# A change to a kernel

A Trainium2 kernel in raw Bass. Each change is traced through the code before it is run; then its result is given, and at the end why.

## The inputs

From the reference program:

~~~python
D_MODEL = 1024
BATCH = 1
SEQ = 512
DEPTH = 1
CHUNK = 64
MAX_STREAM_CHUNKS = 64
POOL_WINDOWS = (2, 4, 8, 16)
POOL_GROUPS = len(POOL_WINDOWS)
D_POOL = D_MODEL // 2
POOL_GW = D_POOL // POOL_GROUPS
D_CONV = D_MODEL // 2
CONV_WIDTH = 31
N_HEADS = 8
QK_NOPE = 64
QK_ROPE = 32
V_HEAD = 64
Q_LORA = 384
KV_LORA = 256
ROPE_THETA = 10000.0
Q_BLOCK = 128
N_BRANCH = 3
OFF_CONV = D_POOL
OFF_Q = OFF_CONV + 2 * D_CONV
OFF_KV = OFF_Q + Q_LORA
OFF_KR = OFF_KV + KV_LORA
OFF_GATE = OFF_KR + QK_ROPE
D_IN = OFF_GATE + N_BRANCH * D_MODEL
IN_SPLITS = (OFF_CONV, OFF_Q, OFF_KV, OFF_KR, OFF_GATE)
N_EXPERTS = 16
N_GROUPS = 4
EXPERTS_PER_GROUP = N_EXPERTS // N_GROUPS
TOPK_GROUPS = 1
TOP_K = 2
D_EXPERT = 512
MOE_BLOCK = 128
D_PLE = 256
DEEPNORM_ALPHA = (2 * DEPTH) ** 0.25
DEEPNORM_BETA = (8 * DEPTH) ** -0.25
LN_EPS = 1e-5
RMS_EPS = 1e-6
DEPTH_2 = 2
N_EVEN = (DEPTH_2 + 1) // 2
N_ODD = DEPTH_2 // 2
ALPHA = (2 * DEPTH_2) ** 0.25
BETA = (8 * DEPTH_2) ** -0.25
def setup_inputs(seed=0):
    out = dict(first_inputs(seed))
    for name, value in second_inputs(seed + 1).items():
        if name != "x":
            out[name + "_2"] = value
    return out
def setup_inputs(seed=0):
    import zlib
    import numpy as np
    out = dict(_drawn_inputs(seed))
    spreads = {}
    factors = {'conv_ln_b': 3.173,
     'q_norm_g': 5.097,
     'kv_norm_g': 4.255,
     'ssm_conv_b_2': 8.0,
     'ssm_d_2': 3.714,
     'ssm_norm_g_2': 8.0,
     'ffn_conv_b_2': 8.0}
    for name, (base, spread) in spreads.items():
        noise = np.random.default_rng([zlib.crc32(name.encode()), seed]).standard_normal(out[name].shape)
        drawn = base * np.exp(spread * noise) if base else spread * noise
        out[name] = jnp.asarray(drawn.astype(out[name].dtype))
    for name, factor in factors.items():
        out[name] = (out[name] * factor).astype(out[name].dtype)
    return out
~~~

## The kernel

This version passes the check below. Parts that the changes do not touch are left out, as marked.

~~~python
from contextlib import ExitStack
import numpy as np
import concourse.bass as bass
from concourse import mybir
F32 = mybir.dt.float32
I32 = mybir.dt.int32
ALU = mybir.AluOpType
ACT = mybir.ActivationFunctionType
AX = mybir.AxisListType
P = 128
S = 512
D = 1024
C8 = D // P
NT = S // P
# ... lines 15 to 31 left out
NEG = -1e30
TWO_PI = 2.0 * np.pi
MAGIC = 1.5 * 2.0 ** 23
STAGES = [("in", 19, 5), ("uq", 3, 8), ("uk", 1, 4), ("uv", 1, 0), ("att", 0, 4 * HEADS1),
          ("branch", 24, 0), ("wout", 12, 12), ("pg", 6, 6), ("ple", 4, 16),
# ... lines 37 to 43 stand in the diff
def starts(rows, k):
    out, at = {}, 0
    for row in rows:
        out[row[0]] = at
        at += row[k]
    return out, at
SLAB0, NSLABS = starts(STAGES, 1)
# ... lines 51 to 56 stand in the diff
       ("ssm_norm_g", 8), ("ffn_conv0", 132), ("ffn_conv1", 132), ("ffn_b0", 44), ("ffn_b1", 44),
       ("lnm0_g", 8), ("lnm0_b", 8), ("lnm1_g", 8), ("lnm1_b", 8), ("lnf0_g", 8), ("lnf0_b", 8),
       ("lnf1_g", 8), ("lnf1_b", 8), ("dt_bias", 1), ("a_log", 1), ("b_f", 1), ("router_bias", 16),
       ("router", 128), ("w_dt", 128), ("w_f", 128), ("pool_w", 512)]
PAR0, NPAR = starts(PAR, 1)
CST = [("mean_d", 128), ("ln_eps", 1), ("rms_eps", 1), ("zero", 1), ("one", 1),
       ("ident", 128), ("ones", 128), ("mean_p", 128), ("mask_fox", 128), ("mask_mla", 128), ("mask_ssd", 128), ("invcnt", 64),
# ... lines 64 to 66 left out
NFIRST = CST0["ident"]
# ... lines 68 to 71 left out
MOE = dict(XG=0, XST=2048, YO=4096, SGB=6144, ACTB=6656, ACTT=7168, PG=7680, XTK=11776, SEL=15872, MT=17920,
           YG=22016, PLE=31712)
# ... lines 74 to 78 left out
class Count:
    def __init__(self, sem):
        self.sem, self.n, self.i, self.per = sem, 0, None, 0
    def inc(self, ins):
        ins.then_inc(self.sem, 1)
        self.n += 1
    def now(self, back=0):
        return self.n - back if self.i is None else self.i * self.per + (self.n - self.first * self.per - back)
    def enter(self, i, per, first=0):
        self.i, self.per, self.base, self.first = i, per, self.n, first
# ... lines 89 to 95 left out
def build(nc, w_stream, x, p, positions, par, cst, sel16, x_tok, y_slots, out):
    with ExitStack() as ctx:
        def sb(name, cols, dt=F32):
            return ctx.enter_context(nc.sbuf_tensor(name, [P, cols], dt))
        def sem(name):
            return ctx.enter_context(nc.semaphore(name))
        ring = sb("ring", NS * SLAB * P)
        Xt, Rt, SQt = sb("X", C8 * S), sb("R", C8 * S), sb("SQ", C8 * S)
        X, R, SQ = (t[:, :].rearrange("p (c s) -> p c s", s=S) for t in (Xt, Rt, SQt))
# ... lines 105 to 109 left out
        bank = [ctx.enter_context(nc.psum_tensor(f"bank{i}", [P, S], F32)) for i in range(8)]
        slab_full = [sem(f"slab_full{i}") for i in range(NS)]
        slab_used = sem("slab_used")
        e_full, e_used = [sem(f"e_full{i}") for i in range(ES)], sem("e_used")
        e_mfull, e_afull, x_index, pool_waited = (
            sem(n) for n in ("e_mfull", "e_afull", "x_index", "pool_waited"))
        e_mout, e_aout = [sem(f"e_mout{i}") for i in range(4)], [sem(f"e_aout{i}") for i in range(4)]
        m_full, a_full = sem("m_full"), sem("a_full")
        m_out = [sem(f"m_out{i}") for i in range(4)]
        a_out = [sem(f"a_out{i}") for i in range(4)]
        constants_loaded, first_loaded, warm = sem("constants_loaded"), sem("first_loaded"), sem("warm")
        x_loaded = [sem(f"x_loaded{n}") for n in range(len(X_PARTS))]
        loaded, p_loaded, sel_loaded = sem("loaded"), sem("p_loaded"), sem("sel_loaded")
        dve_step, act_step = sem("dve_step"), sem("act_step")
        ln_centred, ln_rstd, ln_scaled = sem("ln_centred"), sem("ln_rstd"), sem("ln_scaled")
        ln_squared, ln_done = sem("ln_squared"), sem("ln_done")
        r_centred, r_squared, r_sums, r_mean2, r_var, r_std, r_scaled, x_done = (
            sem(n) for n in ("r_centred", "r_squared", "r_sums", "r_mean2", "r_var", "r_std", "r_scaled", "x_done"))
        conv_in, pads_zero, pool_mixed, rope_q, k_rope, k_rope_in = (
            sem("conv_in"), sem("pads_zero"), sem("pool_mixed"), sem("rope_q"), sem("k_rope"), sem("k_rope_in"))
        att_q, att_v, att_masked, att_max, att_rs, att_prob = (
            sem(n) for n in ("att_q", "att_v", "att_masked", "att_max", "att_rs", "att_prob"))
        merged = sem("merged")
        b_full = [sem(f"b_full{n}") for n in range(2)]
        b_prod, b_copy, b_sum, b_out, b_weights, b_inputs = (
            sem(n) for n in ("b_prod", "b_copy", "b_sum", "b_out", "b_weights", "b_inputs"))
        routed, xtok_sent, slots_known, experts_known, slots_split, table_known = (
            sem(n) for n in ("routed", "xtok_sent", "slots_known", "experts_known", "slots_split", "table_known"))
        tok_sum, y_filled, gate_done, r_early, in_gate = (
            sem(n) for n in ("tok_sum", "y_filled", "gate_done", "r_early", "in_gate"))
        half_summed, half_centred, half_squared, half_squares, half_scaled, half_done = (
            sem(n) for n in ("half_summed", "half_centred", "half_squared", "half_squares", "half_scaled", "half_done"))
        xg_loaded, yo_sent = [sem(f"xg_loaded{n}") for n in range(2)], [sem(f"yo_sent{n}") for n in range(2)]
        yg_loaded = [sem(f"yg_loaded{n}") for n in range(2 * NT)]
        sc_in, sc_y, xbc_conv, xbc_done, dt_e, dt_ln, a_neg, dt_ready = (
            sem(n) for n in ("sc_in", "sc_y", "xbc_conv", "xbc_done", "dt_e", "dt_ln", "a_neg", "dt_ready"))
        ssd_dx, ssd_prev, ssd_l, ssd_e, ssd_m, ssd_d, ssd_u, dte = (
            sem(n) for n in ("ssd_dx", "ssd_prev", "ssd_l", "ssd_e", "ssd_m", "ssd_d", "ssd_u", "dte"))
        ffn_conv, ffn_g, ffn_silu = sem("ffn_conv"), sem("ffn_g"), sem("ffn_silu")
        st_prod, st_copy, st_sum, st_out, st_weights, st_inputs = (
# ... lines 150 to 156 stand in the diff
            return part[:, base:base + 1] if i is None else part[:, bass.ds(i * per + base, 1)]
        def pmat(name, k, w):
            return part[:, PAR0[name] + k * w:PAR0[name] + (k + 1) * w]
        def cm(name, w=P, rows=slice(0, P)):
            return cstt[rows, CST0[name]:CST0[name] + w]
        def ar(at, n, w=S, rows=slice(0, P)):
            return arena[rows, at:at + n * w].rearrange("p (c s) -> p c s", s=w)
        ident, ones, mean_p, mean_d = cm("ident"), cm("ones"), cm("mean_p"), cm("mean_d")
# ... lines 165 to 174 left out
        SGB, ACTB, ACTT = (arena[:, _o[n]:_o[n] + S] for n in ("SGB", "ACTB", "ACTT"))
        PG, XTK, YG, MT = ar(_o["PG"], 8), ar(_o["XTK"], 4, D), ar(_o["YG"], 2 * NT, D), ar(_o["MT"], 4, D)
# ... lines 177 to 200 left out
        def down_tile(b, last=False):
            return 4 * b + (2 if last else 4)
# ... lines 203 to 208 left out
        def down_slab(b, last=False):
            return 12 * b + (8 if last else 16)
# ... lines 211 to 215 left out
        ZS, XBC, BT, CBS = ar(_s["ZS"], 8), ar(_s["XBC"], 12), ar(_s["BT"], 2), ar(_s["CB"], 2)
# ... lines 217 to 219 left out
        DT, DTE, ACS, TK = (arena[:, _s[n]:_s[n] + S] for n in ("DTV", "DTE", "ACS", "TK"))
# ... lines 221 to 225 left out
        H = S // 2
# ... lines 227 to 256 left out
        STAGE_SLABS = {"in": (SLAB0["in"] + 5, 2), "gates": (SLAB0["branch"], 2), **{n: (SLAB0[n], 2) for n in ("s_in", "up0", "down0", "fqk", "up1", "down1")}}
# ... lines 258 to 309 left out
        RNORM = {name: dict(index=n, first=T0[stage] + {"sout": 4, "down0": -4, "down1": -4}.get(stage, 0), alpha=alpha)
                 for n, (name, stage, alpha) in enumerate((
                     ("ln1", "wout", ALPHA1), ("lnm0", "sout", ALPHA2), ("lnf0", "down0", ALPHA2),
                     ("lnm1", "fout", ALPHA2), ("lnf1", "down1", ALPHA2)))}
        DOWN_OF = {"lnf0": "down0", "lnf1": "down1"}
        HALF = (slice(0, H), slice(H, S))
# ... lines 316 to 318 left out
        def r_tile(name, m, h):
            return RNORM[name]["first"] + (m if m < 4 else m + 4 * h)
        def r_square(name, m, h):
            return 12 * RNORM[name]["index"] + (m if m < 4 else m + 4 * h) + 1
        def done(name, h, k):
            if name in RNORM:
                return x_done, 16 * RNORM[name]["index"] + 8 * h + k + 1
            return half_done, 16 * LN[name]["index"] + 8 * h + k + 1
# ... lines 327 to 332 left out
            return T0["ple"] + (m if m < 4 else 4 + 6 * h + PLE_HALF[h].index((0, m)))
        def pairs(v, j, h):
            return v[:, 2 * j:2 * j + 2, HALF[h]]
        def twice(v):
            return v.rearrange("p (o s) -> p o s", o=1).to_broadcast([P, 2, H])
# ... lines 338 to 343 stand in the diff
        def m_ready(eng, t, i=None, per=0):
            eng.wait_ge(m_full, lin(i, per, t + 1))
        def a_ready(eng, t, i=None, per=0):
            eng.wait_ge(a_full, lin(i, per, t + 1))
        def m_read(eng, t, i=None, per=0):
            eng.wait_ge(m_out[t % 4], lin(i, per // 4, t // 4 + 1))
        def a_read(eng, t, i=None, per=0):
            eng.wait_ge(a_out[t % 4], lin(i, per // 4, t // 4 + 1))
# ... lines 352 to 363 left out
        def abank(t):
            return bank[4 + t % 4]
        @block.sync
        def _(sp):
            for n, (h, k0, k1) in enumerate(X_PARTS):
                sp.dma_start(X[:, k0:k1, HALF[h]], x[k0 * P:k1 * P, HALF[h]].rearrange("(c p) s -> p c s", p=P))\
# ... lines 370 to 381 left out
            def run(first, last, back):
                rounds = (last - first) // NS
                with sp.Fori(0, rounds) as i:
                    for slab in range(first, first + NS):
                        load(slab, i * NS + (slab - back), i, NS)
                for slab in range(first + rounds * NS, last):
# ... lines 388 to 394 left out
            sp.wait_ge(a_full, A0["att"] + 4 * HEADS1)
            for r in range(12):
                if r - 2 in BPLAIN:
                    sp.wait_ge(a_full, proj_tile(2 * (r - 2) + 1) + 1)
# ... lines 399 to 431 left out
            for h in range(2):
                for k in range(C8):
                    sp.wait_ge(*done("lnf1", h, k))
                    sp.dma_start(out[k * P:(k + 1) * P, HALF[h]], X[:, k, HALF[h]]).then_inc(out_done, 16)
            sp.wait_ge(out_done, 2 * 16 * C8)
        @block.tensor
        def _(pe):
# ... lines 439 to 476 left out
            def stats(name, waits=(), between=None):
# ... lines 478 to 481 left out
                if n["ln"]:
# ... lines 483 to 487 left out
                    mm.then_inc(a_full, 1)
# ... lines 489 to 497 left out
                mm.then_inc(a_full, 1)
            def provisional_mean(name):
# ... lines 500 to 505 left out
                pe.matmul(abank(t)[:, :], mean_p, R[:, 0], start=True, stop=True).then_inc(a_full, 1)
            def half_mean(name, h):
# ... lines 508 to 520 left out
                mm.then_inc(a_full, 1)
            def half_mean_square(name, h):
# ... lines 523 to 531 left out
                mm.then_inc(a_full, 1)
            def r_stats(name, h):
# ... lines 534 to 540 left out
                pe.matmul(abank(t)[:, 0:H], mean_d, R[:, 7, HALF[h]], start=False, stop=True).then_inc(a_full, 1)
                pe.wait_ge(r_squared, r_square(name, 7, h))
                pe.matmul(abank(t + 1)[:, 0:H], mean_d, square_of(7)[:, HALF[h]], start=False, stop=True)\
                    .then_inc(a_full, 1)
# ... lines 545 to 563 left out
            def four_by_halves(t0, name, between):
                n0 = st["n"]
                for h in range(2):
                    for j in range(4):
# ... lines 568 to 572 left out
                        for k in range(C8):
                            if j == 0:
                                pe.wait_ge(*done(name, h, k))
# ... lines 576 to 585 left out
            def attention(name, first, second, third=None, fourth=None):
# ... lines 587 to 597 left out
                def transposes(h, i=None):
                    pe.wait_ge(att_prob, lin(i, 8, 4 * (a["h0"] + h + 1)))
                    for n, blocks in enumerate((((0, 0), (1, 0), (2, 0), (3, 0)), ((1, 1), (2, 1), (3, 1)),
# ... lines 601 to 603 left out
                        for m, (q, k) in enumerate(blocks):
                            tr = pe.transpose(abank(t)[:, m * P:(m + 1) * P],
                                              a["PR"][:, 4 * (h % 2) + q, k * P:(k + 1) * P], ident)
                        tr.then_inc(a_full, 1)
                def values(h, i=None):
# ... lines 609 to 612 left out
                    for n, blocks in enumerate((((0, 0, 0), (1, 1, 512)),
# ... lines 614 to 620 left out
                        mm.then_inc(a_full, 1)
# ... lines 622 to 645 left out
            def products_of(stage, norm, between=None):
# ... lines 647 to 665 left out
                def eight_products():
                    for h in range(2):
                        for n in range(4):
# ... lines 669 to 674 left out
                            for k in range(C8):
                                if n == 0:
                                    pe.wait_ge(*done(norm, h, k))
# ... lines 678 to 697 left out
                def product(p, out, w, v, start, used=0, normed=False, between=None):
                    for n, k in enumerate(chunk_pairs(p)):
                        if normed:
                            pe.wait_ge(*done(norm, 0, 2 * k))
# ... lines 702 to 790 left out
            def latent_values():
                for t in range(NT):
                    a_read(pe, A0["uv"] + t - 4)
                for k in range(2):
                    w = weights(4)
                    for t in range(NT):
                        mm = pe.matmul(abank(A0["uv"] + t)[:, :], CKV[:, k, t * P:(t + 1) * P], w,
                                       start=(k == 0), stop=(k == 1))
                        signal(mm, a_full if k == 1 else None)
            def pool_mixes():
                for g in range(4):
# ... lines 802 to 804 left out
                    pe.matmul(abank(t)[:, :], pmat("pool_w", g, P), UP[:, g, 16:16 + S], start=True, stop=True)\
                        .then_inc(a_full, 1)
# ... lines 807 to 809 left out
            def projection(n):
# ... lines 811 to 818 left out
                mm.then_inc(a_full, 1)
# ... lines 820 to 822 left out
            def branch_product(p, q):
# ... lines 824 to 835 left out
                def inputs(o, part):
                    return lambda k: v[:, k, o, HALF[part]]
                if q == 1:
                    if p == 0:
                        for n in range(4):
                            a_read(pe, A0["att"] + 4 * HEADS1 - 4 + n)
                        for out in (b, c):
                            pe.matmul(out, ident, cstt[:, 0:H], start=True, stop=True)
# ... lines 844 to 873 left out
                              None if p in (0, 8) else lambda q: branch_product(p - 1, q))
                st["n"] += 2
                if p == 7:
                    pe.wait_ge(b_out, 4 * branch_number(6) + 3)
                    stats("convln", [(merged, 1)], lambda: projections(7))
# ... lines 879 to 912 stand in the diff
                a_read(pe, t - 4)
                for q in range(NT):
                    for r in range(q + 1):
                        pe.matmul(abank(t)[:, 16 * q:16 * q + 16], cm("before") if r == q else ones,
                                  KIN[:, 16 * r:16 * r + 16], start=(r == 0), stop=(r == q))
# ... lines 918 to 920 left out
                mm.then_inc(a_full, 1)
            def slot_table():
                t = A0["slots"]
# ... lines 924 to 927 left out
                mm.then_inc(a_full, 1)
            four_by_halves(T0["pg"], "ln1", {(0, 0): stats_and_route, (0, 3): route_on, (1, 0): count,
# ... lines 930 to 942 left out
            def x_transposes(b, i=None):
                pe.wait_ge(xg_loaded[b % 2], lin(i, 16, 16 * (b // 2 + 1)))
                for n in range(3):
# ... lines 946 to 948 left out
                    for j in range(3 * n, min(3 * n + 3, C8)):
                        tr = pe.transpose(abank(t)[:, (j - 3 * n) * P:(j - 3 * n + 1) * P],
                                          XG[:, b % 2, j * P:(j + 1) * P], ident)
                    tr.then_inc(e_afull, 1)
            def act_transposes(b, i=None):
# ... lines 954 to 956 left out
                for j in range(4):
                    tr = pe.transpose(abank(t)[:, j * P:(j + 1) * P], ACTB[:, j * P:(j + 1) * P], ident)
                tr.then_inc(e_afull, 1)
            def up(b, half, i=None):
                if half == 0:
                    for n in range(3):
                        ea_read(pe, xt_tile(b) + n, i)
                wide(gate_tile(b) + half, [XST[:, C8 * (b % 2) + k] for k in range(C8)], up_slab(b) + 4 * half, i)
            def down(b, i=None, last=False):
                ea_read(pe, actt_tile(b), i)
                for half in range(2):
                    wide(down_tile(b, last) + half, [ACTT[:, k * P:(k + 1) * P] for k in range(4)],
                         down_slab(b, last) + 2 * half, i)
            def block_of_slots(b, i=None):
                up(b, 0, i)
                act_transposes(b - 1, i)
                x_transposes(b + 1, i)
                up(b, 1, i)
# ... lines 975 to 981 stand in the diff
            tile(pg_tile(4), Xr)
            tile(pg_tile(5), Xr, within=(5, first_transposes))
            for m in (2, 3, 4):
                m_read(pe, pg_tile(m))
            up(0, 0)
# ... lines 987 to 1002 left out
            def ple_half(h, between={}):
                n0 = st["n"]
                for j, (gate, m) in enumerate(PLE_HALF[h]):
# ... lines 1006 to 1011 left out
                    for k, v in enumerate(chunks):
                        at = ((slab % NS) * SLAB + block + k) * P
                        mm = pe.matmul(mbank(t)[:, 0:H], ring[:, at:at + P], v[:, HALF[h]],
# ... lines 1015 to 1021 left out
            def token_transposes(h):
                pe.wait_ge(tok_sum, 2 * h + 2)
                for j in range(4):
                    t = A0[f"mout{h}"] + j
                    a_read(pe, t - 4)
                    for n in range(4):
                        k, q = 2 * j + n // 2, 2 * h + n % 2
                        tr = pe.transpose(abank(t)[:, n * P:(n + 1) * P], MT[:, q, k * P:(k + 1) * P], ident)
                    tr.then_inc(a_full, 1)
# ... lines 1031 to 1035 left out
            def sixteen_rows(name, w):
                t = A0[name]
                a_read(pe, t - 4)
                for k in range(C8):
                    r = 64 * (k % 2)
                    mm = pe.matmul(abank(t)[r:r + 16, :], pmat(w, k, 16), X[:, k], start=(k < 2), stop=(k >= C8 - 2))
                mm.then_inc(a_full, 1)
# ... lines 1043 to 1045 left out
            def sout_first(count):
                for at in range(first_done[0], first_done[0] + count):
# ... lines 1048 to 1055 left out
                first_done[0] += count
# ... lines 1057 to 1067 left out
            for n, src in enumerate((ACS, DT, DTE)):
                for c in range(NT):
                    tr = pe.transpose(abank(t)[:, 64 * n + 16 * c:64 * n + 16 * c + 16],
                                      src[0:16, c * P:(c + 1) * P], ident[0:16, 0:16])
            tr.then_inc(a_full, 1)
            sout_first(2)
            pe.wait_ge(xbc_done, 12)
            for g in range(2):
                t = A0["btok"] + g
                a_read(pe, t - 4)
                for c in range(NT):
                    tr = pe.transpose(abank(t)[:, c * P:(c + 1) * P], XBC[:, 8 + g, c * P:(c + 1) * P], ident)
                tr.then_inc(a_full, 1)
            for c in range(NT):
                for g in range(2):
                    t = A0["xtok"] + 2 * c + g
                    a_read(pe, t - 4)
                    for j in range(4):
                        tr = pe.transpose(abank(t)[:, j * P:(j + 1) * P], XBC[:, 4 * g + j, c * P:(c + 1) * P], ident)
                    tr.then_inc(a_full, 1)
                    if c:
                        sout_first(1)
            for g in range(2):
# ... lines 1091 to 1095 left out
                mm.then_inc(a_full, 1)
            a_read(pe, A0["btok"])
            a_read(pe, A0["btok"] + 1)
            for c in range(NT - 1):
                for g in range(2):
# ... lines 1101 to 1103 left out
                    pe.matmul(abank(t)[:, :], BT[:, g, c * P:(c + 1) * P], DX[:, 2 * c + g],
                              start=True, stop=True).then_inc(a_full, 1)
            def decays(j):
                for n in range(2):
# ... lines 1108 to 1111 left out
                    mm.then_inc(a_full, 1)
# ... lines 1113 to 1118 left out
            for j in range(C8):
# ... lines 1120 to 1141 left out
                mm.then_inc(a_full, 1)
# ... lines 1143 to 1202 left out
        def _(act):
# ... lines 1204 to 1210 left out
            def normalise(name, between=None):
# ... lines 1212 to 1214 left out
                act.activation(STD[:, :], abank(t)[:, :], ACT.Sqrt, bias=cm(n["eps"], 1),
                               scale=1.0 / (n["c"] * P)).then_inc(a_out[t % 4], 1)
# ... lines 1217 to 1260 left out
            def half_deviation(name, h):
                t = A0[f"{name}_{h}"] + 1
                a_ready(act, t)
                act.activation(STD[:, HALF[h]], abank(t)[:, 0:H], ACT.Sqrt, bias=cm("ln_eps", 1))\
                    .then_inc(a_out[t % 4], 1)
# ... lines 1266 to 1277 left out
            def attention(name, early, later=None):
# ... lines 1279 to 1289 left out
                def transposed(h, n, i=None):
                    t, at, w = transposed_tile(name, h, n), (0, 512, 896)[n], (512, 384, 384)[n]
                    a_ready(act, t, i, 8)
                    act.activation(a["PTS"][h % 2][:, at:at + w], abank(t)[:, 0:w], ACT.Copy).then_inc(a_out[t % 4], 1)
                def output(h, n, i=None):
# ... lines 1295 to 1297 left out
                    act.activation(o, abank(t)[:, 0:H], ACT.Copy).then_inc(a_out[t % 4], 1)
# ... lines 1299 to 1342 left out
            act.activation(SIN, RT[:, 0], ACT.Sin, bias=cm("zero", 1)).then_inc(act_step, 1)
            act.activation(COS, RT[:, 1], ACT.Sin, bias=cm("zero", 1)).then_inc(act_step, 1)
            step.n = 2
            def copies(stage, p, i=None, behind=None):
                a, e, b, c = (st_bank(stage, n)[:, 0:H] for n in range(4))
                act.wait_ge(st_prod, st_at("prod", stage, p, 1, i))
                act.activation(b, a, ACT.Copy).then_inc(st_copy, 1)
# ... lines 1350 to 1352 left out
                act.activation(PROD[stage], e, ACT.Copy).then_inc(st_copy, 1)
# ... lines 1354 to 1358 left out
                act.activation(c, b, ACT.Copy).then_inc(st_copy, 1)
                if behind:
                    behind(3)
            def outputs(stage, p, first, second, i=None, free1=None, free2=None, fn=ACT.Copy,
# ... lines 1363 to 1368 left out
                act.activation(first[:, 0:H], a, fn, **of1).then_inc(st_out, 1)
                act.wait_ge(st_prod, st_at("prod", stage, p, 6, i))
                act.activation(first[:, H:S], b, fn, **of1).then_inc(st_out, 1)
# ... lines 1372 to 1382 left out
            act.activation(UP[:, 3, 16:16 + S], mbank(t)[:, :], ACT.Copy).then_inc(m_out[t % 4], 1)
# ... lines 1384 to 1407 left out
            def split_heads(dst, t, j, scale):
                m_ready(act, t)
                act.activation(dst[0:64, 2 * j], mbank(t)[0:64, :], ACT.Copy, scale=scale).then_inc(act_step, 1)
                act.activation(dst[0:64, 2 * j + 1], mbank(t)[64:128, :], ACT.Copy, scale=scale)\
# ... lines 1412 to 1416 left out
            def latent_values():
                for k in range(4):
                    t = A0["uv"] + k
                    a_ready(act, t)
                    act.activation(ATT["att"]["V"][:, k], abank(t)[:, :], ACT.Copy).then_inc(a_out[t % 4], 1)
            def pooled_chunks():
                for g in range(4):
                    t = A0["poolw"] + g
                    a_ready(act, t)
                    act.activation(ZB[:, g], abank(t)[:, :], ACT.Identity, bias=cm("zero", 1),
                                   scale=pc("pool_scale", g)).then_inc(a_out[t % 4], 1)
                act.wait_ge(*done("ln_in", 1, C8 - 1))
                spare = NB - LEAST
                act.dma_start(y_slots[LEAST:NB].rearrange("b p (c s) -> p b c s", s=S),
                              X[:, 0:2].rearrange("p (o c) s -> p o c s", o=1).to_broadcast([P, spare, 2, S]))\
# ... lines 1432 to 1444 left out
            def branch_copy(p, q):
# ... lines 1446 to 1448 left out
                if q == 1:
                    if j:
                        act.wait_ge(b_out, 4 * j - 1)
                    act.activation(b, a, ACT.Copy).then_inc(b_copy, 1)
                elif q == 2:
                    if j:
                        act.wait_ge(b_sum, 2 * j)
                    act.activation(BPROD, e, ACT.Copy).then_inc(b_copy, 1)
                else:
                    if j:
                        act.wait_ge(b_out, 4 * j)
                    act.activation(c, b, ACT.Copy).then_inc(b_copy, 1)
            for p in range(12):
                if p == 8:
                    squares("convln")
                    normalise("convln", lambda: copies("gates", 8))
                else:
# ... lines 1466 to 1482 stand in the diff
                m_ready(act, t)
                act.activation(PG[:, m, cs], mbank(t)[:, 0:cs.stop - cs.start], ACT.Sigmoid).then_inc(m_out[t % 4], 1)
            for m in range(6):
                ple_gate(m)
            def silu(b, i=None):
# ... lines 1488 to 1491 left out
                act.activation(SGB, ebank(t)[:, :], ACT.Silu).then_inc(e_mout[t % 4], 1)
            def send(b, i=None, last=False):
                t = down_tile(b, last)
# ... lines 1495 to 1498 left out
            def finish(b, i=None, last=False):
                t = actt_tile(b)
                ea_ready(act, t, i)
                act.activation(ACTT, abank(t)[:, :], ACT.Copy).then_inc(e_aout[t % 4], 1)
                if b:
                    send(b - 1, i)
                t = down_tile(b, last)
# ... lines 1506 to 1508 left out
                act.activation(YO[:, b % 2, 0:S], ebank(t)[:, :], ACT.Copy).then_inc(e_mout[t % 4], 1)
# ... lines 1510 to 1534 left out
            def log1p_in(b, src_tile, bias):
                t = A0[src_tile]
                a_ready(act, t)
                act.activation(b[0:16, 0], abank(t)[0:16, :], ACT.Identity, bias=pc(bias, 0, slice(0, 16)))
                act.activation(b[0:16, 5], abank(t)[64:80, :], ACT.Copy).then_inc(a_out[t % 4], 1)
# ... lines 1540 to 1545 left out
            def to_ends():
                act.wait_ge(dte, 1)
                for c in range(NT):
                    last = ACS[0:16, (c + 1) * P - 1:(c + 1) * P]
                    ins = act.activation(DTE[0:16, c * P:(c + 1) * P], ACS[0:16, c * P:(c + 1) * P], ACT.Exp,
                                         bias=last, scale=-1.0)
# ... lines 1552 to 1559 left out
            for n in range(4):
                act.wait_ge(st_prod, ST["s_in"]["prod"] + n + 1)
                act.activation((IN1, IN2)[n % 2][:, n // 2], st_bank("s_in", n)[:, :], ACT.Copy).then_inc(st_out, 1)
# ... lines 1563 to 1593 left out
            act.activation(TK[:, 0:192], abank(t)[:, 0:192], ACT.Copy).then_inc(a_out[t % 4], 1)
            for g in range(2):
                t = A0["btok"] + g
                a_ready(act, t)
                act.activation(BT[:, g], abank(t)[:, :], ACT.Copy).then_inc(a_out[t % 4], 1)
            for g in range(2):
                t = A0["cb"] + g
                a_ready(act, t)
                act.activation(CBS[:, g], abank(t)[:, :], ACT.Copy).then_inc(a_out[t % 4], 1)
            for n in range(6):
                t = A0["state"] + n
                a_ready(act, t)
                act.activation(SQ[:, n], abank(t)[:, :], ACT.Copy).then_inc(a_out[t % 4], 1)
# ... lines 1607 to 1623 left out
            def ffn(layer, after):
# ... lines 1625 to 1636 left out
                for n in range(4):
                    act.wait_ge(st_prod, ST[stage]["prod"] + n + 1)
                    act.activation(FP[:, n, 2:2 + S], st_bank(stage, n)[:, :], ACT.Copy).then_inc(st_out, 1)
# ... lines 1640 to 1684 left out
            for q in range(NT):
                t = T0["fv"] + q
                m_ready(act, t)
                act.activation(ATT["fatt"]["V"][:, q, 0:S], mbank(t)[:, :], ACT.Copy).then_inc(m_out[t % 4], 1)
            def more_values():
                for q in range(NT):
                    t = A0["fv"] + q
                    a_ready(act, t)
                    act.activation(ATT["fatt"]["V"][:, q, S:2 * S], abank(t)[:, :], ACT.Copy).then_inc(a_out[t % 4], 1)
# ... lines 1694 to 1697 left out
        def _(dve):
# ... lines 1699 to 1701 left out
            def norm_dve(name, between=None):
                n = NORMS[name]
                t = A0[name]
                if n["ln"]:
# ... lines 1706 to 1712 left out
                    dve.engine_nop().then_inc(a_out[t % 4], 1)
# ... lines 1714 to 1723 left out
            def attention(name):
# ... lines 1725 to 1748 left out
                def transposed(h, i=None):
                    t = transposed_tile(name, h, 1)
                    a_ready(dve, t, i, 8)
                    dve.tensor_copy(a["PTS"][h % 2][:, 512:896], abank(t)[:, 0:384]).then_inc(a_out[t % 4], 1)
# ... lines 1753 to 1768 left out
            def sums_of_weights(stage, p, i=None):
                first, each = STAGE_SLABS[stage]
# ... lines 1771 to 1810 left out
            def sums_of_inputs(stage, norm):
                t0 = ST[stage]["inputs"]
                lo, hi = XE[:, :, :, 0:H], XE[:, :, :, H:S]
                dve.wait_ge(*done(norm, 1, 6))
                dve.tensor_tensor(TS[:, 0], lo[:, :, 0], hi[:, :, 0], ALU.subtract).then_inc(st_inputs, 1)
                dve.wait_ge(*done(norm, 1, 7))
# ... lines 1817 to 1822 left out
            def residual_norm(name, last_gate=None):
# ... lines 1824 to 1828 left out
                def shift(m):
# ... lines 1830 to 1836 left out
                    else:
                        ins.then_inc(a_out[t0 % 4], 1)
# ... lines 1839 to 1859 left out
                def variance(h):
# ... lines 1861 to 1865 left out
                    dve.engine_nop().then_inc(a_out[t % 4], 1)
                def centre_chunk(k, h):
# ... lines 1868 to 1871 left out
                    else:
                        ins.then_inc(a_out[t % 4], 1)
# ... lines 1874 to 2000 left out
            def half_centre(name, h):
# ... lines 2002 to 2007 left out
                dve.engine_nop().then_inc(a_out[t % 4], 1)
# ... lines 2009 to 2023 left out
            def x_sums(h):
# ... lines 2025 to 2029 left out
                dve.tensor_tensor(half_sums(h), half_sums(h), pairs(X, 2, h), ALU.add).then_inc(half_summed, 1)
# ... lines 2031 to 2094 left out
            for p in range(7):
# ... lines 2096 to 2109 left out
                if p == 6:
                    dve.wait_ge(act_step, 2)
# ... lines 2112 to 2165 left out
            def merge(n):
# ... lines 2167 to 2175 left out
                dve.tensor_tensor(RT[:, m % 2], abank(t)[:, :], g, ALU.mult).then_inc(a_out[t % 4], 1)
# ... lines 2177 to 2269 left out
                    dve.wait_ge(ln_done, norm_done("convln", 3))
                    sums_of_branch_inputs(2)
            merge(22)
            sync()
            dve.engine_nop().then_inc(merged, 1)
# ... lines 2275 to 2280 stand in the diff
            rb = part[:, PAR0["router_bias"]:PAR0["router_bias"] + 16]
            for q in range(NT):
                c = slice(16 * q, 16 * q + 16)
                step.inc(dve.tensor_tensor(SEL[:, c], AFF[:, c], rb, ALU.add))
            step.inc(dve.memset(CMP[:, :], 0.0))
            def order(src, n):
# ... lines 2287 to 2295 left out
                step.inc(dve.tensor_reduce(RANK[:, 0:4 * n], c4, AX.X, ALU.add))
# ... lines 2297 to 2304 left out
            step.inc(dve.tensor_reduce(GSC[:, 0:16], SEL[:, 64:128].rearrange("p (g e) -> p g e", e=4), AX.X, ALU.add))
# ... lines 2306 to 2312 left out
            step.inc(dve.tensor_reduce(GSC[:, 0:4], AFF[:, 0:64].rearrange("p (q e) -> p q e", e=16), AX.X, ALU.add))
# ... lines 2314 to 2321 left out
            t = A0["count"]
            a_ready(dve, t)
# ... lines 2324 to 2326 left out
            step.inc(dve.tensor_reduce(DTMP[:, 0:16], CNT[:, 0:64].rearrange("p (j e) -> p e j", e=16), AX.X, ALU.add))
# ... lines 2328 to 2336 left out
            step.inc(dve.tensor_reduce(BEXP, BCMP.rearrange("p (b e) -> p b e", e=16), AX.X, ALU.add))
# ... lines 2338 to 2341 left out
            step.inc(dve.tensor_reduce(RCNT, RTMP, AX.X, ALU.add))
# ... lines 2343 to 2350 left out
            ins.then_inc(a_out[t % 4], 1)
# ... lines 2352 to 2392 left out
            dve.engine_nop().then_inc(a_out[t % 4], 1)
# ... lines 2394 to 2401 left out
            def product(b, i=None):
# ... lines 2403 to 2407 left out
                dve.tensor_tensor(ACTB, ebank(t)[:, :], SGB, ALU.mult).then_inc(e_mout[t % 4], 1)
# ... lines 2409 to 2451 left out
            def ln2_add(h):
                sync()
                t = A0[f"mout{h}"]
                for j in range(4):
                    a_ready(dve, t + j)
                    dve.tensor_tensor(pairs(R, j, h), pairs(R, j, h),
                                      abank(t + j)[:, :].rearrange("p (k s) -> p k s", s=H), ALU.add)\
                        .then_inc(a_out[(t + j) % 4], 1)
# ... lines 2460 to 2592 left out
            for c in range(NT):
                for g in range(2):
# ... lines 2595 to 2603 left out
                    dve.tensor_tensor(XDT[:, c, g * 512:g * 512 + 512].rearrange("p (h f) -> p h f", f=64), src,
                                      by_head(1), ALU.mult).then_inc(a_out[t % 4], 1)
# ... lines 2606 to 2609 left out
            def finish_pair(j):
                t = pair_tile(j)
                a_ready(dve, t)
                dve.scalar_tensor_tensor(out=YY[:, 8 + j], in0=XBC[:, j], scalar=pc("ssm_d", j), in1=abank(t)[:, :],
                                         op0=ALU.mult, op1=ALU.add).then_inc(a_out[t % 4], 1)
                a_read(dve, t)
                dve.tensor_tensor(YY[:, 8 + j], YY[:, 8 + j], ZS[:, j], ALU.mult).then_inc(sc_y, 1)
            for j in range(C8):
                for h in (2 * j, 2 * j + 1):
# ... lines 2619 to 2628 left out
                    dve.engine_nop().then_inc(a_out[t % 4], 1)
# ... lines 2630 to 2757 left out
        def _(pool):
# ... lines 2759 to 2831 left out
            pool.wait_ge(a_full, A0["ln2_1"])
# ... lines 2833 to 2890 left out
        at = off[6] + g * D
# ... lines 2892 to 2901 left out
    for at in (0, 4 * D, 3 * D):
# ... lines 2903 to 3019 left out
~~~

## The check

Each version is built for the chip and then run in the instruction-level simulator with its race detector on. The run must end, and the outputs must be finite and agree with the reference within bounds. A version can fail by a data race, a semaphore race, a deadlock, NaN or inf, wrong values, a read of memory that it has not written, or a refusal by the build. The simulator fills memory that was never written with NaN and refuses most reads of bytes that still belong to an earlier tile. The race detector takes semaphore waits and drains, with what follows from them, as order. Queue order serves between TensorE's matmuls and transposes, except in the row-tile case below; on another engine it does not order a compute instruction's write after an earlier compute instruction's read, whatever the distance. It also counts as data races, when nothing orders them, two engines on one PSUM bank and 32-partition quadrant, reads included; two matmuls from different row tiles of one tiling mode into one bank and quadrant; and two Pool instructions in which different Q7 cores both read or both write the same 16 partitions, the cores being counted from each operand's start partition. A wait on an engine's compute instruction covers its earlier compute instructions. Most reads of SBUF or PSUM bytes last written under another tensor's name are refused, padding included.

## Change 1, to the kernel above

~~~diff
--- before.py
+++ after.py
@@ -37,7 +37,7 @@
           ("s_in", 44, 0), ("sout", 20, 16), ("up0", 44, 0), ("down0", 34, 8), ("fqk", 16, 0), ("fv", 8, 4),
           ("fatt", 0, 4 * FOX_H), ("fout", 12, 12), ("up1", 44, 0), ("down1", 34, 8)]
 AUX = [("ln_in_0", 2), ("ln_in_1", 2), ("qrms", 1), ("kvrms", 1), ("uv", 4), ("poolw", 4), ("att", 4 * HEADS1), ("convln", 4), ("proj", 2), ("ln1", 5),
-       ("route", 1), ("xtok1", 8), ("count", 1), ("slots", 1), ("mout0", 4), ("ln2_0", 2), ("mout1", 4), ("ln2_1", 2),
+       ("logits", 2), ("xtok1", 9), ("count", 1), ("slots", 1), ("mout0", 4), ("ln2_0", 2), ("mout1", 4), ("ln2_1", 2),
        ("dt", 1), ("acst", 1), ("btok", 2), ("xtok", 8), ("cb", 2),
        ("state", 6), ("head", 25), ("grms1", 1), ("lnm0", 5), ("lnf0", 5), ("f", 1),
        ("fv", 4), ("fatt", 4 * FOX_H), ("lnm1", 5), ("lnf1", 5)]
@@ -51,6 +51,7 @@
 T0, _ = starts(STAGES, 2)
 A0, _ = starts(AUX, 1)
 A0["grms0"] = A0["head"] + 22
+A0["route"] = A0["xtok1"] + 4
 PAR = [("ln_in_g", 8), ("ln_in_b", 8), ("b_gate", 24), ("pool_scale", 4), ("conv_dw", 4 * TAPS), ("conv_b", 4),
        ("conv_ln_g", 4), ("conv_ln_b", 4), ("q_norm_g", 3), ("kv_norm_g", 2), ("ln1_g", 8), ("ln1_b", 8),
        ("ln2_g", 8), ("ln2_b", 8), ("sc_conv", 24), ("ssm_conv", 48), ("ssm_conv_b", 12), ("ssm_d", 8),
@@ -150,7 +151,7 @@
             sem(n) for n in ("st_prod", "st_copy", "st_sum", "st_out", "st_weights", "st_inputs"))
         f_e, f_ln, f_cum, f_rows, f_ones, acs_twice = (
             sem(n) for n in ("f_e", "f_ln", "f_cum", "f_rows", "f_ones", "acs_twice"))
-        out_done = sem("out_done")
+        out_done, logits_zero = sem("out_done"), sem("logits_zero")
         def pc(name, j=0, rows=slice(0, P)):
             return part[rows, PAR0[name] + j:PAR0[name] + j + 1]
         def column(i, per, base):
@@ -338,6 +339,9 @@
         def half_sums(h):
             return pairs(SQ, 1, 1 - h)
         LN = {"ln_in": dict(index=0, src=X), "ln2": dict(index=1, src=R)}
+        def xtok_tile(n):
+            return A0["xtok1"] + (n if n < 4 else n + 1)
+        LOGITS = SGB
         def proj_tile(n):
             return A0["convln"] + n - 13 if n < 16 else A0["proj"] + n - 22
         block = ctx.enter_context(nc.Block())
@@ -879,34 +883,42 @@
             projections(11)
             pe.wait_ge(merged, 2)
             out_tiles("ln1", [MG[:, k] for k in range(C8)], "gates", late=(merged, 3))
-            def route(q):
+            def logits(h):
+                t = A0["logits"] + h
+                a_read(pe, t - 4)
+                for k in range(C8):
+                    pe.wait_ge(*done("ln1", h, k))
+                    r = 64 * (k % 2)
+                    mm = pe.matmul(abank(t)[r:r + 16, 0:H], pmat("router", k, 16), X[:, k, HALF[h]],
+                                   start=(k < 2), stop=(k >= C8 - 2))
+                mm.then_inc(a_full, 1)
+            def route():
                 t = A0["route"]
-                if q == 0:
+                a_read(pe, t - 4)
+                for h in range(2):
+                    a_read(pe, A0["logits"] + h)
+                for q in range(NT):
+                    for r in (0, 64):
+                        mm = pe.matmul(abank(t)[:, 16 * q:16 * q + 16], LOGITS[0:80, q * P:(q + 1) * P],
+                                       ident[0:80, r:r + 16], start=(r == 0), stop=(r == 64))
+                mm.then_inc(a_full, 1)
+            def x_by_token(first, last):
+                for n in range(first, last):
+                    q, half = n // 2, n % 2
+                    t = xtok_tile(n)
                     a_read(pe, t - 4)
-                for k in range(C8):
-                    if q in (0, 2):
-                        pe.wait_ge(*done("ln1", q // 2, k))
-                    mm = pe.matmul(abank(t)[:, 16 * q:16 * q + 16], X[:, k, q * P:(q + 1) * P],
-                                   pmat("router", k, 16), start=(k == 0), stop=(k == C8 - 1))
-                if q == NT - 1:
-                    mm.then_inc(a_full, 1)
-            def x_by_token():
-                for q in range(NT):
-                    for half in range(2):
-                        t = A0["xtok1"] + 2 * q + half
-                        a_read(pe, t - 4)
-                        for j in range(4):
-                            tr = pe.transpose(abank(t)[:, j * P:(j + 1) * P], X[:, 4 * half + j, q * P:(q + 1) * P],
-                                              ident)
-                        tr.then_inc(a_full, 1)
+                    for j in range(4):
+                        tr = pe.transpose(abank(t)[:, j * P:(j + 1) * P], X[:, 4 * half + j, q * P:(q + 1) * P],
+                                          ident)
+                    tr.then_inc(a_full, 1)
             def stats_and_route():
                 r_stats("ln1", 1)
-                route(0)
-                route(1)
+                logits(0)
             def route_on():
-                route(2)
-                route(3)
-                x_by_token()
+                logits(1)
+                x_by_token(0, 4)
+                route()
+                x_by_token(4, 8)
             def count():
                 t = A0["count"]
                 pe.wait_ge(routed, 1)
@@ -975,7 +987,7 @@
                 down(b - 1, i)
             def first_transposes():
                 for n in range(6, C8):
-                    a_read(pe, A0["xtok1"] + n)
+                    a_read(pe, xtok_tile(n))
                 a_read(pe, A0["count"])
                 a_read(pe, A0["slots"])
                 x_transposes(0)
@@ -1466,17 +1478,26 @@
                     copies("gates", p, None, None if p == 0 else lambda q: branch_copy(p - 1, q))
                 gate_outputs(p)
             residual_norm("ln1")
+            for h in range(2):
+                t = A0["logits"] + h
+                a_ready(act, t)
+                if h == 0:
+                    act.wait_ge(logits_zero, 1)
+                act.activation(LOGITS[0:16, HALF[h]], abank(t)[0:16, 0:H], ACT.Copy).then_inc(act_step, 1)
+                act.activation(LOGITS[64:80, HALF[h]], abank(t)[64:80, 0:H], ACT.Copy).then_inc(a_out[t % 4], 1)
+            def x_by_token(first, last):
+                for n in range(first, last):
+                    t, q, half = xtok_tile(n), n // 2, n % 2
+                    a_ready(act, t)
+                    act.activation(XTK[:, q, half * S:(half + 1) * S], abank(t)[:, :], ACT.Copy)\
+                        .then_inc(a_out[t % 4], 1)
+            x_by_token(0, 4)
             t = A0["route"]
             a_ready(act, t)
             act.activation(AFF[:, 0:64], abank(t)[:, 0:64], ACT.Sigmoid).then_inc(a_out[t % 4], 1)
-            for q in range(NT):
-                for half in range(2):
-                    t = A0["xtok1"] + 2 * q + half
-                    a_ready(act, t)
-                    act.activation(XTK[:, q, half * S:(half + 1) * S], abank(t)[:, :], ACT.Copy)\
-                        .then_inc(a_out[t % 4], 1)
+            x_by_token(4, 8)
             for n in range(4, 8):
-                a_read(act, A0["xtok1"] + n)
+                a_read(act, xtok_tile(n))
             act.dma_start(x_tok.rearrange("(q p) d -> p q d", p=P), XTK).then_inc(xtok_sent, 16)
             def ple_gate(m, h=0):
                 t, cs = pg_tile(m, h), HALF[h] if m >= 6 else slice(0, S)
@@ -2275,6 +2296,7 @@
             merge(23)
             sync()
             dve.engine_nop().then_inc(merged, 1)
+            dve.memset(LOGITS[0:64, :], 0.0).then_inc(logits_zero, 1)
             dve.wait_ge(y_filled, 16)
             residual_norm("ln1")
             a_read(dve, A0["route"])
~~~

### Trace

1. The hunks, in order.
- AUX: `("route", 1), ("xtok1", 8)` becomes `("logits", 2), ("xtok1", 9)`. Two more tiles on `a_full`, `a_out` and banks 4 to 7.
- `A0["route"] = A0["xtok1"] + 4`.
- New semaphore `logits_zero`.
- `xtok_tile(n)` skips the route tile. `LOGITS = SGB`, 512 columns of `arena`.
- TensorE: `logits(h)` writes PSUM partitions 0:16 and 64:80. `route()` multiplies `LOGITS[0:80]` by columns of `ident`. `x_by_token` is split in two.
- `first_transposes` uses `xtok_tile`.
- ScalarE: two copies per half into `LOGITS`, the first incrementing `act_step`. The token copies are split around the Sigmoid.
- VectorE: memset of `LOGITS[0:64, :]` after the merges.

2. Tile numbers. The AUX sizes before the changed row are 2+2+1+1+4+4+32+4+2+5 = 57, with HEADS1 taken as N_HEADS = 8.
- Logits are tiles 57 and 58, `xtok1` is 59 to 67, route is 63, count is 68 (66 before).
- TensorE increments `a_full` in the order 57, 58, 59 to 62, 63, 64 to 67. This matches the numbering.
- Each tile gets one `a_out` increment from ScalarE, in the same order.
- Does the shift by 2 break a rolled loop? The printed loops with a period on these tiles use `per` 8, a multiple of 4, and `t % 4` comes from `A0`.
- The expert blocks use `abank(t)` with their own numbering, behind four reads in `first_transposes`. These were tiles 64, 65, 66, 67 and are now `xtok_tile(6)` = 66, `xtok_tile(7)` = 67, 68 and 69. All four residues modulo 4 are still covered.
- Bank choices of `st_bank` and of later stages are left out.

3. `logits(h)`. Tile 57 uses `bank[5]`. `a_read(pe, 53)` waits for `a_out[1] >= 14`, and tile 57's own read makes that 15.
- Even k goes to partitions 0:16 and odd k to 64:80, with `start` at k = 0 and k = 1.
- Does the start at k = 1 clear the bits of the k = 0 group? The Trainium skill, PSUM — Partial Sum Buffer, states that a start clears the bank only in the quadrants written, and that groups in different quadrants are independent. Quadrants 0 and 2 therefore accumulate separately.
- Both operands span 128 partitions from 0, so these are column tiles of one row tile.
- The waits `done("ln1", h, k)` cover all eight chunks of each half, as the removed `route(q)` waits did. `x_by_token(0, 4)` follows `logits(1)`, which has waited on both halves.

4. `route()`. Tile 63 uses `bank[7]`. `a_read(pe, 59)` waits for the ScalarE copy of the bank's previous tile.
- `a_read` of 57 and 58 waits on the second copy of each half. That wait also covers the first copy.
- For r = 0, `ident[0:80, 0:16]` selects rows 0:16. For r = 64, `ident[0:80, 64:80]` selects rows 64:80. The sum is even chunks plus odd chunks, as tokens by experts, shape [128, 16].
- Each q closes its group before the next start, so only bits are cleared and the data stays.
- Rows 16:64 are multiplied by zero and must be finite. The memset writes them, and rows 64:80 are written in both halves by the copies.
- The order is memset, `logits_zero`, ScalarE copies, `a_out`, TensorE. The contraction reads only written bytes.

5. The memset against earlier users of the bytes. `SGB` is `arena` columns 6144:6656, which earlier stages may use under other views.
- The memset follows `sync()` and the `merged` nop, so it is ordered after earlier VectorE work, if `sync` waits as its use suggests.
- At that point TensorE has still to run `out_tiles("ln1", [MG[:, k] ...], late=(merged, 3))`. Does `MG`, or a buffer of the weight sums, overlap 6144:6656? The offsets are left out.
- The later writer is `silu` into `SGB`. It waits for an expert tile that TensorE produces after `route()`, so the read comes first.

6. Neighbours of the two ScalarE copies. They write disjoint partitions of `LOGITS` and read one bank from a single engine. After `logits_zero`, VectorE does not touch these tiles until `a_read(dve, A0["route"])`, which now resolves to tile 63. No conflict arises here.

7. Wait cycles. VectorE reaches the memset without depending on the new ScalarE wait.
- ScalarE's `residual_norm("ln1")` precedes the copies. TensorE's `logits(0)` needs only half 0, as `route(0)` did.
- `x_by_token(4, 8)` on TensorE waits for tiles 60 to 63, which ScalarE reads in order.
- `ple_gate` follows these copies, as it followed the earlier ones. The `pg` tiles issued between `stats_and_route` and `route_on` use the m banks and do not block. No cycle forms.

8. The increments of `act_step`. The hunk adds `.then_inc(act_step, 1)` twice, directly on the instruction.
- The semaphore is counted in Python: `step.n = 2` is set by hand after the two direct increments on SIN and COS. Outside a rolled loop `Count.now` returns `self.n - back`, and `Count.inc` raises `n` by one with its increment.
- The hunk neither calls `step.inc` nor adjusts `step.n`.
- `split_heads` has the same direct form; the lines after it (1412 to 1416) are left out, so whether it adjusts the count is not printed.
- After the hunk the hardware value is 2 above the count, if the two agreed before it.
- Does a later wait use the count? With count n and value n+2, a later `step.inc` gives count n+1 and value n+3. A wait for n+1 is then already met, by the first `LOGITS` copy, so it no longer orders the write it was meant for.
- `log1p_in` on ScalarE writes `b[0:16, 0]` and `b[0:16, 5]`; lines 1540 to 1545, which follow it, are left out. The later waits on `act_step` are not printed, nor any later reset of `step.n`.
- If such a wait exists, it is met by the wrong increments and a ScalarE read follows its write unordered. In rolled loops `now` uses `i * per` on the same offset, with the same shift.

9. Weighing. Tile numbering, the PSUM groups, the written rows and the wait graph all close on printed lines. Two places stay open.
- The hunk's uncounted increments put `act_step` two further ahead of the count on every schedule. This becomes a fault at the first later wait through `step`, which then leaves a write and its read unordered.
- The memset may overlap a live view of `arena`; if so it is met earlier and is also a data race.
- Neither is certain from the printed lines. The direct increments may be compensated or never waited on.
- The forecast is a data race, with a semaphore race next and a pass well within reach.

Verdict before the run: it fails with a data race (chance of passing: 47 in 100).

### Result

The version passed the check. It also gave the right result on a Trainium2 chip.

## Why change 1 passed

A near version failed with a data race:

~~~text
PsumBankConflict: PSUM bank conflict (core 0): PE WRITE(bank7) and the earlier PE WRITE(bank7) both use PSUM bank 7, partitions 0-31, and nothing orders them: the earlier instruction is PE instruction #1183 and engine PE is only synchronized with PE instructions through #1170. PSUM collision: two Tensor Engine matmuls from different row tiles (stationary operands at SBUF partitions 0 and 64, tiling mode 32x128) write the same PSUM bank quadrant (partitions 0-127 and 0-127) without ordering. The PE array runs different row tiles of one tiling mode concurrently; on trn2 this is NRT error 1004 (PSUM_COLLISION) at 4 or more fp32 columns per matmul and silently wrong sums at 1-2 columns.
[cut]
~~~

From that version to this one:

~~~diff
--- before.py
+++ after.py
@@ -152,5 +152,5 @@
         f_e, f_ln, f_cum, f_rows, f_ones, acs_twice = (
             sem(n) for n in ("f_e", "f_ln", "f_cum", "f_rows", "f_ones", "acs_twice"))
-        out_done = sem("out_done")
+        out_done, logits_zero = sem("out_done"), sem("logits_zero")
         def pc(name, j=0, rows=slice(0, P)):
             return part[rows, PAR0[name] + j:PAR0[name] + j + 1]
@@ -900,6 +900,6 @@
                 for q in range(NT):
                     for r in (0, 64):
-                        mm = pe.matmul(abank(t)[:, 16 * q:16 * q + 16], LOGITS[r:r + 16, q * P:(q + 1) * P],
-                                       ident[r:r + 16, r:r + 16], start=(r == 0), stop=(r == 64))
+                        mm = pe.matmul(abank(t)[:, 16 * q:16 * q + 16], LOGITS[0:80, q * P:(q + 1) * P],
+                                       ident[0:80, r:r + 16], start=(r == 0), stop=(r == 64))
                 mm.then_inc(a_full, 1)
             def x_by_token(first, last):
@@ -1482,4 +1482,6 @@
                 t = A0["logits"] + h
                 a_ready(act, t)
+                if h == 0:
+                    act.wait_ge(logits_zero, 1)
                 act.activation(LOGITS[0:16, HALF[h]], abank(t)[0:16, 0:H], ACT.Copy).then_inc(act_step, 1)
                 act.activation(LOGITS[64:80, HALF[h]], abank(t)[64:80, 0:H], ACT.Copy).then_inc(a_out[t % 4], 1)
@@ -2295,4 +2297,5 @@
             sync()
             dve.engine_nop().then_inc(merged, 1)
+            dve.memset(LOGITS[0:64, :], 0.0).then_inc(logits_zero, 1)
             dve.wait_ge(y_filled, 16)
             residual_norm("ln1")
~~~

The place most open to a fault was `route()`, which adds two groups of logits, held in `LOGITS` rows 0:16 and 64:80, into one PSUM bank.

The near version used `LOGITS[r:r + 16, ...]` and `ident[r:r + 16, r:r + 16]` for r = 0 and 64. Its stationary operands start at partitions 0 and 64, the two row tiles that the message names, and both write `bank[7]`, which is tile 63's bank if HEADS1 is 8. The deciding rule is in the message and in the Trainium skill, PSUM — Partial Sum Buffer: different row tiles of one tiling mode may not write one bank and quadrant unsynchronised, and queue order does not serve. The two sources agree.

This version reads `LOGITS[0:80, ...]` and `ident[0:80, r:r + 16]` for both r. Every operand starts at partition 0, so the eight matmuls share one row tile and queue order holds. The columns of `ident` now select the group.

The wider contraction reads rows 16:64. `dve.memset(LOGITS[0:64, :], 0.0).then_inc(logits_zero, 1)` writes them, and `act.wait_ge(logits_zero, 1)` places the copies after it. TensorE's `a_read` of both logits tiles then covers the memset too. Dropping the memset alone was not run.

`logits(h)` also uses 0 and 64, but as output partitions: column tiles in separate quadrants.

The trace in hindsight. Step 8 produced the wrong forecast. It found "After the hunk the hardware value is 2 above the count", then rested on "If such a wait exists". It assumed that a later wait through `step` reads `act_step` without a correction. No such wait is printed; the only printed wait on `act_step` is `dve.wait_ge(act_step, 2)`, for SIN and COS. The passing kernel's `split_heads` has the same direct increment on its first copy. Step 9's "neither is certain from the printed lines" called for a pass. The race detector flagged neither this nor step 5's possible overlap of the memset, though both stand in the passing version.

Step 4 checked the sums, the bits and the written rows of `route()`, but never asked whether its two matmuls per q share a row tile. `LOGITS[0:80` and `ident[0:80` both start at partition 0, which closes that risk. The tile numbers in step 2 recount correctly.

To carry over. Where a change accumulates matmuls with fewer than 128 contraction rows into one PSUM bank, check that their SBUF operands start at the same partition, and that any rows added to achieve this are written before the read. A semaphore offset from compute increments, as here, becomes a fault when a wait depends on it; where no such wait is printed, it is weak ground for forecasting a failure.
